# A change to a kernel

A Trainium2 kernel in raw Bass. Each change is traced through the code before it is run; then its result is given, and at the end why.

## The inputs

From the reference program:

~~~python
D_MODEL = 1024
BATCH = 1
SEQ = 512
DEPTH = 2
GRID_W = 64
CTX_LEN = 256
HEAD_DIM = 64
D_MIX = D_MODEL
W_SC = D_MIX // 4
W_CF = D_MIX // 4
W_GA = D_MIX // 4
W_WA = D_MIX - W_SC - W_CF - W_GA
N_HEADS_GA = W_GA // HEAD_DIM
N_KV_GA = N_HEADS_GA // 2
N_HEADS_WA = W_WA // HEAD_DIM
N_KV_WA = N_HEADS_WA // 2
SC_WIDTH = 3
CF_WIDTH = 31
WINDOW = 128
BLOCK = 128
ROPE_THETA = 10000.0
N_GROUPS = 4
N_PER_GROUP = 8
N_EXPERTS = N_GROUPS * N_PER_GROUP
TOP_K = 2
D_EXPERT = D_MODEL // 2
MOE_BLOCK = 128
NORM_EPS = 1e-6
NEG = -1e30
PROJ_SIZES = (W_SC, W_SC, W_SC, 2 * W_CF,
              W_GA, N_KV_GA * HEAD_DIM, N_KV_GA * HEAD_DIM,
              W_WA, N_KV_WA * HEAD_DIM, N_KV_WA * HEAD_DIM)
D_IN = sum(PROJ_SIZES)
kernel_name = 'hybrid_head_group_flow_block'
_drawn_inputs = setup_inputs
def setup_inputs(seed: int = 0) -> dict:
    key = jax.random.key(seed)
    ks = iter(jax.random.split(key, 27))
    L, D = DEPTH, D_MODEL
    def nrm(shape, scale):
        return jax.random.normal(next(ks), shape, jnp.float32) * scale
    def gain(shape):
        return 1.0 + nrm(shape, 0.05)
    return {
        'x': nrm((BATCH, SEQ, D), 1.0),
        'c': nrm((BATCH, D), 1.0),
        'ctx': nrm((BATCH, CTX_LEN, D), 1.0),
        'c_ctx': nrm((D,), 1.0),
        'mod_w': nrm((L, D, 6 * D), 0.5 * D ** -0.5),
        'mod_b': nrm((L, 6 * D), 0.02),
        'norm1_g': gain((L, D)),
        'norm2_g': gain((L, D)),
        'w_in': nrm((L, D, D_IN), D ** -0.5),
        'conv_a_w': nrm((L, SC_WIDTH, W_SC), SC_WIDTH ** -0.5),
        'conv_b_w': nrm((L, CF_WIDTH, W_CF), CF_WIDTH ** -0.5),
        'conv_b_b': nrm((L, W_CF), 0.02),
        'ln_b_g': gain((L, W_CF)),
        'ln_b_b': nrm((L, W_CF), 0.02),
        'qn_c_g': gain((L, HEAD_DIM)),
        'kn_c_g': gain((L, HEAD_DIM)),
        'qn_d_g': gain((L, HEAD_DIM)),
        'kn_d_g': gain((L, HEAD_DIM)),
        'sink_d': nrm((L, N_HEADS_WA), 0.5),
        'w_out': nrm((L, D_MIX, D), D_MIX ** -0.5),
        'rg_w': nrm((L, D, N_GROUPS), D ** -0.5),
        'rg_b': nrm((L, N_GROUPS), 0.01),
        're_w': nrm((L, D, N_EXPERTS), D ** -0.5),
        're_b': nrm((L, N_EXPERTS), 0.01),
        'e_gate': nrm((L, N_EXPERTS, D, D_EXPERT), D ** -0.5),
        'e_up': nrm((L, N_EXPERTS, D, D_EXPERT), D ** -0.5),
        'e_down': nrm((L, N_EXPERTS, D_EXPERT, D), D_EXPERT ** -0.5),
    }
def setup_inputs(seed=0):
    import zlib
    import numpy as np
    out = dict(_drawn_inputs(seed))
    spreads = {}
    factors = {'ctx': 2.824,
     'conv_b_b': 7.803,
     'ln_b_g': 5.269,
     'ln_b_b': 8.0,
     'qn_c_g': 8.0,
     'kn_c_g': 8.0,
     'qn_d_g': 8.0,
     'kn_d_g': 8.0,
     'sink_d': 8.0,
     'rg_b': 52.759,
     're_b': 6.211}
    for name, (base, spread) in spreads.items():
        noise = np.random.default_rng([zlib.crc32(name.encode()), seed]).standard_normal(out[name].shape)
        drawn = base * np.exp(spread * noise) if base else spread * noise
        out[name] = __import__('jax').numpy.asarray(drawn.astype(out[name].dtype))
    for name, factor in factors.items():
        out[name] = (out[name] * factor).astype(out[name].dtype)
    return out
~~~

## The kernel

This version passes the check below. Parts that the changes do not touch are left out, as marked.

~~~python
from contextlib import ExitStack
import concourse.bass as bass
from concourse import mybir
F32 = mybir.dt.float32
I32 = mybir.dt.int32
U32 = mybir.dt.uint32
ACT = mybir.ActivationFunctionType
ALU = mybir.AluOpType
AX = mybir.AxisListType
P = 128
D = 1024
KD = D // P
S = 512
C = 256
DEPTH = 2
XT, CT = S // P, C // P
NT = XT + CT
TOK = S + C
HD = 64
SCALE = HD ** -0.5
W_SC, W_CF, TAPS_A, TAPS_B = 256, 256, 3, 31
NG, NPG = 4, 8
NE = NG * NPG
DE = 512
B = 64
MAXB = NE + 2 * TOK // B
# ... lines 27 to 33 left out
for _name, _width in (("ident", P), ("ones", P), ("before", P), ("mask_prev", P), ("mask_next", P),
                      ("cos", XT * HD), ("sin", XT * HD), ("slot", 2 * B), ("limit", 2 * TOK // B // 2),
                      ("token", NT), ("slot_row", 1), ("half", 1), ("select", 2), ("eps", 1)):
# ... lines 37 to 49 left out
QKV_UNITS = 2 * NT
CONV_ORDER = (6, 7, 8, 9, 0, 1, 2, 3, 4, 5)
def steps_before_attention(layer):
    conv = [("conv", ct) for ct in CONV_ORDER]
    qkv = [("qkv", u) for u in range(QKV_UNITS)]
# ... lines 55 to 63 left out
MOD_FIRST = 4
MOD_CONV = MOD_FIRST + 11
# ... lines 66 to 76 left out
        if chunk_of(layer, step) not in chunks:
# ... lines 78 to 82 left out
def hybrid_flow_block(nc, x, ctx_tokens, conditions, consts, smalls, rows, w_mod, w_in, w_out, w_router,
                      e_gate, e_up, e_down, out):
    stack = ExitStack()
    with stack:
# ... lines 87 to 92 left out
        h2_dram = [nc.dram_tensor(f"h2_dram{l}", ((TOK, S)[l] * 2, D // 2), F32, kind="Internal").ap() for l in range(DEPTH)]
        y_dram = [nc.dram_tensor(f"y_dram{l}", ((2 * (TOK, S)[l] + B) * 2, D // 2), F32, kind="Internal").ap() for l in range(DEPTH)]
# ... lines 95 to 97 left out
        r2 = sb("r2", [P, 6144])
# ... lines 99 to 119 left out
        kT_pad = r1[:, 3072:6144].rearrange("p (g kv t) -> p g kv t", g=2, kv=2)
        h2T = r1[:, 0:2048].rearrange("p (b k t) -> p b k t", b=2, k=KD)
        h2_tok = r1[:, 2048:4096].rearrange("p (b n) -> p b n", b=2)
        scratch = r1[:, 4096:5120].rearrange("p (b n) -> p b n", b=2)
        catT = r2[:, :].rearrange("p (k t) -> p k t", k=8)
        glu_w = 15 + S + 15 + C + 15
        glu = r2[:, 3072:3072 + 2 * glu_w].rearrange("p (i t) -> p i t", i=2)
# ... lines 127 to 133 stand in the diff
        hid = r2[:, 1792:2048]
        hidT = r2[:, 2048:2304].rearrange("p (j h t) -> p j h t", j=2, h=2)
        y_rows = r2[:, 2560:3072]
        xn = r3[:, :].rearrange("p (i n) -> p i n", i=NT)
        v_tok = r3[:, 0:1536].rearrange("p (i n) -> p i n", i=NT)
        qT = r3[:, 1536:4608].rearrange("p (i t) -> p i t", i=4)
        kT = r3[:, 4608:6144].rearrange("p (i t) -> p i t", i=2)
# ... lines 141 to 147 left out
        y_pair = [v.rearrange("p (c n) -> p c n", c=2) for v in (
            r1[:, 2048:4096], r1[:, 4096:6144], r2[:, 0:2048], r2[:, 2048:4096], r2[:, 4096:6144], r3[:, 4096:6144])]
# ... lines 150 to 165 left out
        ident, ones = cst("ident"), cst("ones")
# ... lines 167 to 172 left out
        ps = stack.enter_context(nc.psum_tensor("ps", [P, 8, 512], F32))
        ps_flat = ps[:, :, :].rearrange("p b n -> p (b n)")
# ... lines 175 to 181 left out
        mod_rows, mod_turned, mod_ready = sem("mod_rows"), sem("mod_turned"), sem("mod_ready")
# ... lines 183 to 188 left out
        qk_scaled, qk_ready, qkT_psum, qkT_ready = sems("qk_scaled"), sems("qk_ready"), sems("qkT_psum"), sems("qkT_ready")
        conv_done, ln_psum, ln_centred, ln_sq = sems("conv_done"), sems("ln_psum"), sems("ln_centred"), sems("ln_sq")
        ln_stds, ln_done = sems("ln_stds"), sems("ln_done")
# ... lines 192 to 212 left out
        def streams_of(layer):
            return [(0, 0, S), (1, S, C)][:2 if layer == 0 else 1]
        def key_tiles(layer, group, i):
            if i >= XT:
                return 0, 0
            return (0, XT) if group == 0 else (max(i - 1, 0), min(i + 2, XT))
        def units_of(layer):
# ... lines 220 to 226 stand in the diff
        CONV_AT = {ct: n for n, ct in enumerate(CONV_ORDER)}
        VECTORS = [("g1", 16, g1_b), ("sh2", 24, sh2_b), ("amp2", None, amp2_b), ("g2", 40, g2_b)]
        def bc_list(layer):
            return [(n, m, dst, j) for n, m, dst in VECTORS for j, _, _ in streams_of(layer)]
        def bc_before(layer, name):
            return [v[0] for v in VECTORS].index(name) * len(streams_of(layer))
        def bc_bank(b):
            return 2 + 2 * (b % 2)
        block = stack.enter_context(nc.Block())
# ... lines 236 to 244 stand in the diff
            return ring[:, n % SLOTS, :].rearrange("p (k n) -> p k n", k=4)
        def loaded(n):
            return 16 * (n + 1)
        PAIR = 16 * 2 * 3
        @block.sync
        def _(sp):
            sp.dma_start(const[:, :], consts).then_inc(consts_in, 16)
# ... lines 252 to 270 left out
            def load_static(layer, j):
# ... lines 272 to 275 left out
                src = matrices[kind][m].rearrange("(k p) n -> p k n", p=P)[:, :, a:a + width]
                dst = slot_ap(n, width)
                before_first_half(n)
                sp.dma_start(dst[:, 0:4, :], src[:, 0:4, :]).then_inc(first_half, 16)
                before_second_half(n)
                sp.dma_start(dst[:, 4:8, :], src[:, 4:8, :]).then_inc(second_half, 16)
# ... lines 282 to 285 left out
            def load_expert(layer, j, e, n, turn):
                src = expert_part(layer, j, e)
# ... lines 288 to 294 left out
                sp.dma_start(dst[:, 0:half, :], src[:, 0:half, :]).then_inc(first_half, 16)
                sp.wait_ge(second_half, before)
                sp.dma_start(dst[:, half:, :], src[:, half:, :]).then_inc(second_half, 16)
# ... lines 298 to 319 left out
                            sp.reg_add(count, PAIR * pair, loaded(EXPERTS[layer] + 3 * odd + j - 1))
                            sp.wait_ge((gate_psum, up_psum, y_psum)[j][layer], end)
                            load_expert(layer, j, e, EXPERTS[layer] + 3 * odd + j, pair)
        @block.tensor
        def _(pe):
            def wait_chunk(n):
                pe.wait_ge(first_half, loaded(n))
                pe.wait_ge(second_half, loaded(n))
# ... lines 328 to 334 stand in the diff
                        mm = pe.matmul(ps[32 * g:32 * g + 32, mod_bank(n), :], cond[:, 2 * g + k, :], w[:, 2 * g + k, :],
                                       start=(k == 0), stop=(k == 1), tile_position=(0, 32 * g))
                mm.then_inc(mod_psum[n // 12], 1)
            def mod_turn(n):
                pe.wait_ge(mod_rows, n + 1)
                for t in range(4):
                    at = 8 * n + 2 * t
                    mm = pe.matmul(ps[:, turned_bank(n), at:at + 2], mod_row[:, t * P:(t + 1) * P], cst("select"),
                                   start=True, stop=True)
                mm.then_inc(mod_turned, 1)
            def h1_transposes(layer):
                pe.wait_ge(xn_ready[layer], NT)
                for k in range(KD):
# ... lines 348 to 350 left out
                    for i in range(NT):
                        mm = pe.transpose(ps_flat[:, (k % 2) * 1024 + i * P:(k % 2) * 1024 + (i + 1) * P],
                                          xn[:, i, k * P:(k + 1) * P], ident)
                    mm.then_inc(h1_psum[layer], 1)
            def conv_projection(layer, ct):
# ... lines 356 to 367 left out
                for j, t0, tn in streams_of(layer):
                    for k in range(KD):
                        mm = pe.matmul(ps[:, (ct % 2) * 2 + j, 0:tn], w[:, k, col:col + P],
                                       h1T[:, k, t0:t0 + tn], start=(k == 0), stop=(k == KD - 1))
                mm.then_inc(conv_psum[layer], 1)
            def qk_transposes(layer, u):
                i = u % NT
                pe.wait_ge(qk_ready[layer], u + 1)
                if u >= 2:
                    pe.wait_ge(qkT_ready[layer], u - 1)
                elif layer == 0:
                    pe.wait_ge(mod_rows, MOD_CONV)
                    pe.wait_ge(mod_ready, 3)
                for r in range(2 if is_full(layer, i) else 0):
                    pe.transpose(ps[:, 6 + u % 2, r * P:(r + 1) * P], qk[:, r * P:(r + 1) * P], ident)
                pe.transpose(ps[:, 6 + u % 2, 2 * P:3 * P], qk[:, 256:384], ident).then_inc(qkT_psum[layer], 1)
            def qkv_projection(layer, u):
# ... lines 385 to 389 left out
                    pe.wait_ge(qk_scaled[layer], u - 1)
                elif layer == 0 and u == 1:
                    pe.wait_ge(mod_rows, MOD_CONV)
                c0 = 0 if is_full(layer, i) else 256
                for k in range(KD):
                    mm = pe.matmul(ps[:, 4 + u % 2, c0:512], h1T[:, k, i * P:(i + 1) * P], slot_ap(n)[:, k, c0:512],
                                   start=(k == 0), stop=(k == KD - 1))
# ... lines 397 to 404 stand in the diff
                    src = catT[:, 2:4, :]
                else:
                    pe.wait_ge(ln_sq[layer], 2)
# ... lines 408 to 414 stand in the diff
                a, b = key_tiles(layer, group, i)
                w = (b - a) * P
                q = qT[:, group * 2 + r, i * P:(i + 1) * P]
# ... lines 418 to 425 stand in the diff
                    masks = []
                    if group == 1 and i > 0:
                        masks.append((512 - w, cst("mask_prev")))
                    if group == 1 and i < XT - 1:
                        masks.append((512 - P, cst("mask_next")))
                    pe.matmul(ps[:, bank, 512 - w:512], q, kT_pad[:, group, kv, a * P:b * P], start=True, stop=not masks)
                    for m, (at, mask) in enumerate(masks):
                        pe.matmul(ps[:, bank, at:at + P], ident, mask, start=False, stop=m == len(masks) - 1)
                pe.matmul(ps[:, bank + 1, 0:C], q, kT_pad[:, group, kv, S:TOK], start=True, stop=True).then_inc(s_psum[layer], 1)
            def attend(layer, u, unit, last_pT):
# ... lines 436 to 440 left out
                if last_pT:
                    pe.wait_ge(*last_pT)
                for n in range(len(tiles)):
                    at = 512 - w + n * P
                    mm = pe.transpose(ps_flat[:, 2048 + at:2048 + at + P], prob[:, u % 2, at:at + P], ident)
                mm.then_inc(pT_psum[layer], 1)
            def weigh(layer, pair, unit):
# ... lines 448 to 454 left out
                for n, t in enumerate(tiles):
                    at = 512 - w + n * P
                    for r in range(2):
                        mm = pe.matmul(ps[r * HD:(r + 1) * HD, 6 + pair % 2, 0:P],
                                       v_tok[:, t, group * P + kv * HD:group * P + (kv + 1) * HD],
                                       probT[:, r, at:at + P], start=(n == 0), stop=(n == len(tiles) - 1),
                                       tile_position=(0, r * HD))
                pe.wait_ge(inv_ready[layer], 2 * pair + 2)
                pe.transpose(ps[:, 6 + pair % 2, P:2 * P], inverse[:, pair % 2, :], ident).then_inc(o_psum[layer], 1)
# ... lines 464 to 481 stand in the diff
                    if u % 2:
                        weigh(layer, u // 2, unit)
                    last_pT = (pT_ready[layer], u + 1)
                pe.wait_ge(o_ready[layer], len(units) // 2)
                return last_pT
            def broadcast(layer, b):
                _, column, _, j = bc_list(layer)[b]
# ... lines 489 to 492 left out
                for k in range(KD):
                    value = amp[:, j, k:k + 1] if column is None else mod[:, layer, column + k, j:j + 1]
                    mm = pe.transpose(ps_flat[:, bc_bank(b) * 512 + k * P:bc_bank(b) * 512 + (k + 1) * P],
                                      value.to_broadcast([P, P]), ident)
                mm.then_inc(bc_psum[layer], 1)
            def h2_transposes(layer, i):
# ... lines 499 to 501 left out
                for k in range(KD):
                    mm = pe.transpose(ps_flat[:, 2048 + k * P:2048 + (k + 1) * P], h2_tok[:, i % 2, k * P:(k + 1) * P], ident)
                mm.then_inc(h2T_psum[layer], 1)
            def logits(layer, i):
# ... lines 506 to 508 left out
                for k in range(KD):
                    mm = pe.matmul(ps[:, 6, i * 36:(i + 1) * 36], h2T[:, i % 2, k, :], router_w[:, k, :],
                                   start=(k == 0), stop=(k == KD - 1))
                mm.then_inc(logit_psum[layer], 1)
            def out_projection(layer):
# ... lines 514 to 519 left out
                for u in range(2 * tiles):
# ... lines 521 to 528 left out
                    for k in range(8):
                        mm = pe.matmul(ps[:, u % 2, :], catT[:, k, i * P:(i + 1) * P], w[:, k, :],
                                       start=(k == 0), stop=(k == 7))
                    mm.then_inc(out_psum[layer], 1)
# ... lines 533 to 544 left out
            def ranks(layer):
# ... lines 546 to 548 left out
                pe.matmul(ps[:, 0, 0:tiles * NE], cst("before"), picked[:, 0:tiles, :], start=True, stop=False)
                for back in range(1, tiles):
                    pe.matmul(ps[:, 0, back * NE:tiles * NE], ones, picked[:, 0:tiles - back, :],
                              start=False, stop=back == tiles - 1)
                mm = pe.matmul(ps[:, 1, 0:tiles * NE], ones, picked[:, 0:tiles, :], start=True, stop=True)
                mm.then_inc(rank_psum[layer], 1)
            def lists(layer):
                n = 2 * tiles_of(layer)
                for a in range(n):
                    pe.wait_ge(onehots[layer], a + 1)
                    mm = pe.matmul(ps[:, 2, 0:B], part(2048, 12, 2 * B)[:, a, :], part(3584, 12, B)[:, a, :],
                                   start=(a == 0), stop=(a == n - 1))
                mm.then_inc(list_psum[layer], 1)
            def experts(layer):
                def in_transposes():
                    for j in range(4):
                        mm = pe.transpose(ps[:, 4, j * P:(j + 1) * P], xg[:, j * P:(j + 1) * P], ident)
                    mm.then_inc(xgT_psum[layer], 1)
                def side_by_side(bank, width, x, w, k, last):
                    for g in range(2):
                        mm = pe.matmul(ps[g * B:(g + 1) * B, bank, 0:width], x, w[:, k, g * width:(g + 1) * width],
                                       start=(k == 0), stop=(k == last), tile_position=(0, g * B))
                    return mm
                pe.wait_ge(gathered[layer], 16)
                in_transposes()
                with pe.Fori(0, NE // 2) as pair:
                    for odd in range(2):
# ... lines 576 to 579 left out
                        with pe.Fori(first, end) as q:
                            pe.wait_ge(xgT_ready[layer], q + 1)
                            pe.wait_ge(first_half, loaded(n) + PAIR * pair)
                            for k in range(KD):
                                if k == KD // 2:
                                    pe.wait_ge(second_half, loaded(n) + PAIR * pair)
                                mm = side_by_side(0, DE // 2, xgT[:, k % 4, k // 4, :], gate, k, KD - 1)
                            mm.then_inc(gate_psum[layer], 1)
                            pe.wait_ge(first_half, loaded(n + 1) + PAIR * pair)
                            for k in range(KD):
                                if k == KD // 2:
                                    pe.wait_ge(second_half, loaded(n + 1) + PAIR * pair)
                                mm = side_by_side(1, DE // 2, xgT[:, k % 4, k // 4, :], up, k, KD - 1)
                            mm.then_inc(up_psum[layer], 1)
# ... lines 594 to 596 left out
                            for j in range(2):
                                mm = pe.transpose(ps[:, 2, j * P:(j + 1) * P], hid[:, j * P:(j + 1) * P], ident)
                            mm.then_inc(hidT_psum[layer], 1)
# ... lines 600 to 602 left out
                            for k in range(4):
                                if k == 2:
                                    pe.wait_ge(second_half, loaded(n + 2) + PAIR * pair)
                                mm = side_by_side(3, D // 2, hidT[:, k % 2, k // 2, :], down, k, 3)
                            mm.then_inc(y_psum[layer], 1)
            pe.wait_ge(consts_in, 80)
            pe.wait_ge(cond_ready, 1)
            for layer in range(DEPTH):
                turned = None
                started = False
                for kind, n in steps_before_attention(layer):
                    if kind != "mod" and not started:
                        if turned is not None:
                            mod_turn(turned)
                            turned = None
                        h1_transposes(layer)
                        started = True
                    if kind == "conv":
# ... lines 621 to 626 stand in the diff
                    if kind == "mod":
                        if n == MOD_CONV:
                            pe.wait_ge(conv_act[layer], 8)
                            pe.wait_ge(conv_mul[layer], 2)
                        mod_sums(n)
                        turned = n
                if layer == 0:
                    pe.wait_ge(mod_ready, 4)
                last_pT = attention(layer)
                pe.wait_ge(*last_pT)
# ... lines 637 to 645 left out
        def _(ve):
            steps = [0]
            def own(ins):
                steps[0] += 1
                ins.then_inc(vec, 1)
            def settle(back=0):
                ve.wait_ge(vec, steps[0] - back)
            def amplitude(layer, name, column, before):
                for j in range(2):
                    ins = nc.vector.scalar_tensor_tensor(out=amp[:, j, :], in0=mod[:, layer, column:column + KD, j],
                                                         scalar=1.0, in1=sml(layer, name), op0=ALU.add, op1=ALU.mult)
                    ins.then_inc(amp_ready[layer], 1)
                ve.wait_ge(amp_ready[layer], before + 2)
            def mod_copy(layer, first, end, n, turned):
                ve.wait_ge(mod_turned, turned)
                bias = sml(layer, "mod_b")[:, 4 * first:4 * end].unsqueeze(2).to_broadcast([P, 4 * (end - first), 2])
                at = 8 * (12 * layer + first)
                nc.vector.tensor_tensor(mod[:, layer, 4 * first:4 * end, :],
                                        ps[:, n, at:at + 8 * (end - first)].rearrange("p (t j) -> p t j", j=2), bias,
                                        ALU.add).then_inc(mod_ready, 1)
# ... lines 666 to 672 left out
            def h1_context(layer):
                for k in range(KD):
                    ve.wait_ge(h1_psum[layer], k + 1)
                    nc.vector.tensor_scalar(h1T[:, k, S:TOK], ps[:, (k % 2) * 2 + 1, 0:C], amp[:, 1, k:k + 1],
                                            mod[:, layer, k, 1:2], ALU.mult, ALU.add).then_inc(h1_ctx[layer], 1)
            def clear_pads(layer):
                for pads in ((cx, (0, 1 + S, 2 + S + C), 1), (glu, (0, 15 + S, 30 + S + C), 15)):
                    for at in pads[1]:
                        ins = nc.vector.memset(pads[0][:, :, at:at + pads[2]], 0.0)
                ins.then_inc(pads_ready[layer], 1)
                ve.wait_ge(pads_ready[layer], 1)
            def conv_a_group(layer):
                w = sml(layer, "conv_a")
                for i in range(2):
                    ve.wait_ge(conv_act[layer], CONV_ACT[2 + i])
                    ve.wait_ge(conv_psum[layer], CONV_AT[4 + i] + 1)
                    for j, t0, tn in streams_of(layer):
                        at = t0 + 1 + j
                        ins = nc.vector.tensor_tensor(cx[:, i, at:at + tn], cx[:, i, at:at + tn],
                                                      ps[:, (i % 2) * 2 + j, 0:tn], ALU.mult)
                    ins.then_inc(conv_mul[layer], 1)
                for i in range(2):
                    ve.wait_ge(conv_mul[layer], i + 1)
                    for tap in range(TAPS_A):
                        for j, t0, tn in streams_of(layer):
                            src = cx[:, i, t0 + j + tap:t0 + j + tap + tn]
                            dst = conv_a[:, i, t0:t0 + tn]
                            wt = w[:, i * TAPS_A + tap:i * TAPS_A + tap + 1]
                            if tap == 0:
                                own(nc.vector.tensor_scalar(dst, src, wt, None, ALU.mult))
                            else:
                                own(nc.vector.scalar_tensor_tensor(out=dst, in0=src, scalar=wt, in1=dst,
                                                                   op0=ALU.mult, op1=ALU.add))
                        settle()
                    for j, t0, tn in streams_of(layer):
                        own(nc.vector.tensor_tensor(catT[:, i, t0:t0 + tn], catT[:, i, t0:t0 + tn],
                                                    conv_a[:, i, t0:t0 + tn], ALU.mult))
            def glu_product(layer):
                for i in range(2):
                    ve.wait_ge(conv_act[layer], CONV_ACT[8 + i])
                    for j, t0, tn in streams_of(layer):
                        at = t0 + 15 * (1 + j)
                        own(nc.vector.tensor_tensor(glu[:, i, at:at + tn], glu[:, i, at:at + tn],
                                                    catT[:, 2 + i, t0:t0 + tn], ALU.mult))
                settle()
            def conv_b_tap(layer, tap):
                w = sml(layer, "conv_b")
                ns = len(streams_of(layer))
                for i in range(2):
                    if tap:
                        settle(0 if tap == TAPS_B - 1 else ns)
                    for j, t0, tn in streams_of(layer):
                        src = glu[:, i, t0 + 15 * j + tap:t0 + 15 * j + tap + tn]
                        dst = catT[:, 2 + i, t0:t0 + tn]
                        wt = w[:, i * TAPS_B + tap:i * TAPS_B + tap + 1]
                        if tap == 0:
                            own(nc.vector.tensor_scalar(dst, src, wt, sml(layer, "conv_bias")[:, i:i + 1],
                                                        ALU.mult, ALU.add))
                            continue
                        ins = nc.vector.scalar_tensor_tensor(out=dst, in0=src, scalar=wt, in1=dst,
                                                             op0=ALU.mult, op1=ALU.add)
                        if tap == TAPS_B - 1:
                            ins.then_inc(conv_done[layer], 1)
                        else:
                            own(ins)
            def rotate(layer, u):
# ... lines 739 to 767 left out
                ins = nc.vector.tensor_tensor(heads[:, nh - 2:nh, :], heads[:, nh - 2:nh, :],
                                              gains[:, HD:2 * HD].unsqueeze(1).to_broadcast([P, 2, HD]), ALU.mult)
                if i >= XT:
                    ins.then_inc(qk_ready[layer], 1)
                    return
                own(ins)
# ... lines 774 to 786 left out
            def store_qk(layer, u):
                group, i = divmod(u, NT)
                ve.wait_ge(qkT_psum[layer], u + 1)
                bank = ps[:, 6 + u % 2, 0:384].rearrange("p (r t) -> p r t", r=3)
                if is_full(layer, i):
                    own(nc.vector.tensor_copy(qT[:, group * 2:group * 2 + 2, i * P:(i + 1) * P], bank[:, 0:2, :]))
                nc.vector.tensor_copy(kT[:, group, i * P:(i + 1) * P], bank[:, 2, :]).then_inc(qkT_ready[layer], 1)
            def ln_centre(layer):
# ... lines 795 to 801 stand in the diff
            def ln_scale(layer):
                n = S + (C if layer == 0 else 0)
                ve.wait_ge(ln_stds[layer], 1)
                own(nc.vector.reciprocal(ln_std[:, 0:n], ln_std[:, 0:n]))
                settle()
                for i in range(2):
                    nc.vector.tensor_tensor(catT[:, 2 + i, 0:n], catT[:, 2 + i, 0:n], ln_std[:, 0:n],
                                            ALU.mult).then_inc(ln_centred[layer], 1)
            def unit_max(layer, u, unit):
# ... lines 811 to 815 left out
                own(nc.vector.tensor_reduce(stat[:, u % 4, 3:4], ps_flat[:, base + 512 - w:base + TOK], AX.X, ALU.max))
                settle()
                if group == 0:
                    ins = nc.vector.tensor_scalar(stat[:, u % 4, 0:1], stat[:, u % 4, 3:4], -SCALE, None, ALU.mult)
                else:
                    h = 2 * kv + r
                    ins = nc.vector.tensor_scalar(stat[:, u % 4, 0:1], stat[:, u % 4, 3:4], -SCALE,
                                                  nsink[:, layer, h:h + 1], ALU.mult, ALU.min)
                ins.then_inc(neg_max[layer], 1)
# ... lines 825 to 835 left out
            def pair_out(layer, pair, unit):
                i, group, kv, _ = unit
                ve.wait_ge(o_psum[layer], pair + 1)
                own(nc.vector.tensor_copy(inv_rows[:, :], ps[:, 6 + pair % 2, P:2 * P]))
                settle()
                nc.vector.tensor_tensor(catT[:, 4 + 2 * group + kv, i * P:(i + 1) * P], ps[:, 6 + pair % 2, 0:P],
                                        inv_rows[:, :], ALU.mult).then_inc(o_ready[layer], 1)
            def attention(layer):
                units = units_of(layer)
# ... lines 845 to 854 stand in the diff
                    if u % 2 == 0 and u:
                        pair_out(layer, u // 2 - 1, units[u - 1])
                pair_out(layer, len(units) // 2 - 1, units[-1])
            def residual(layer, u):
                tiles = tiles_of(layer)
                c, i = divmod(u, tiles)
                j = 0 if i < XT else 1
# ... lines 862 to 1054 left out
            for layer in range(DEPTH):
                own(nc.vector.tensor_scalar(nsink[:, layer, :], row[:, layer, 4 * HD:4 * HD + 4], -1.0, None, ALU.mult))
                if layer == 0:
                    scale_tokens(layer)
                    mod_copy(0, 0, MOD_FIRST, turned_bank(0), MOD_FIRST)
# ... lines 1060 to 1064 left out
                    scale_tokens(layer)
                h1_context(layer)
                clear_pads(layer)
                glu_product(layer)
                for tap in range(TAPS_EARLY):
                    conv_b_tap(layer, tap)
                conv_a_group(layer)
                if layer == 0:
# ... lines 1073 to 1084 stand in the diff
                for u in range(2 * tiles):
                    if u > tiles:
                        norm2(layer, u - tiles - 1)
                    residual(layer, u)
                norm2(layer, tiles - 1)
                route(layer)
                experts(layer)
                for i in range(tiles):
                    combine(layer, i)
        @block.scalar
        def _(ac):
            steps = [0]
            def own(ins):
                steps[0] += 1
                ins.then_inc(act_step, 1)
            def settle():
                ac.wait_ge(act_step, steps[0])
            eps = cst("eps")
            def rms_of_tokens(layer):
# ... lines 1104 to 1117 left out
                nc.scalar.activation(rstd[:, :], ssq[:, :], ACT.Sqrt, bias=eps, scale=1.0 / D).then_inc(rms_std[layer], 1)
            def h1_latents(layer):
                for k in range(KD):
# ... lines 1121 to 1123 left out
                    nc.scalar.activation(h1T[:, k, 0:S], ps[:, (k % 2) * 2, :], ACT.Identity, bias=mod[:, layer, k, 0:1],
                                         scale=amp[:, 0, k:k + 1]).then_inc(h1_lat[layer], 1)
            def mod_sums(n):
# ... lines 1127 to 1129 left out
                nc.scalar.copy(mod_row[:, :], ps[:, mod_bank(n), :]).then_inc(mod_rows, 1)
            def conv_copies(layer, tiles):
                for ct in tiles:
# ... lines 1133 to 1136 left out
                    for j, t0, tn in streams_of(layer):
                        src = ps[:, i * 2 + j, 0:tn]
                        if ct < 2:
                            ins = nc.scalar.copy(catT[:, i, t0:t0 + tn], src)
                        elif ct < 4:
                            ins = nc.scalar.copy(cx[:, i, t0 + 1 + j:t0 + 1 + j + tn], src)
                        elif ct < 8:
                            ins = nc.scalar.copy(glu[:, i, t0 + 15 * (1 + j):t0 + 15 * (1 + j) + tn], src)
                        else:
                            ins = nc.scalar.activation(catT[:, 2 + i, t0:t0 + tn], src, ACT.Sigmoid)
                    ins.then_inc(conv_act[layer], 1)
            def qkv_copies(layer, u):
# ... lines 1149 to 1160 left out
                nc.scalar.activation(qk_std[:, h0:6], qk_sum[:, h0:6], ACT.Sqrt, bias=eps,
                                     scale=1.0 / HD).then_inc(qk_stds[layer], 1)
            def ln_squares(layer):
                n = S + (C if layer == 0 else 0)
                ac.wait_ge(ln_centred[layer], 1)
                for i in range(2):
                    nc.scalar.activation(square[:, i, 0:n], catT[:, 2 + i, 0:n], ACT.Square).then_inc(ln_sq[layer], 1)
# ... lines 1168 to 1174 stand in the diff
                for i in range(2):
                    ac.wait_ge(ln_centred[layer], i + 2)
                    nc.scalar.activation(catT[:, 2 + i, 0:n], catT[:, 2 + i, 0:n], ACT.Silu,
                                         bias=sml(layer, "ln_b")[:, i:i + 1],
                                         scale=sml(layer, "ln_g")[:, i:i + 1]).then_inc(ln_done[layer], 1)
            def unit_exp(layer, u, unit):
                i, group, kv, r = unit
# ... lines 1182 to 1189 left out
                nc.scalar.activation(prob[:, u % 2, 512 - w:TOK], ps_flat[:, base + 512 - w:base + TOK], ACT.Exp,
                                     bias=stat[:, u % 4, 0:1], scale=SCALE,
                                     accum_out=stat[:, u % 4, 1:2]).then_inc(exp_done[layer], 1)
                if group == 1:
                    h = 2 * kv + r
                    nc.scalar.activation(stat[:, u % 4, 2:3], row[:, layer, 4 * HD + h:4 * HD + h + 1], ACT.Exp,
                                         bias=stat[:, u % 4, 0:1]).then_inc(sink_exp[layer], 1)
            def unit_pT(layer, u, unit):
# ... lines 1198 to 1203 left out
                nc.scalar.copy(probT[:, u % 2, 512 - w:TOK], ps_flat[:, 2048 + 512 - w:2048 + TOK]).then_inc(pT_ready[layer], 1)
            def pad_keys(layer, group):
                ac.wait_ge(qkT_ready[layer], NT * (group + 1))
                ac.wait_ge(qkv_psum[layer], QKV_UNITS)
                ac.wait_ge(keys_zeroed[layer], 4)
                for half, kv in ((slice(0, HD), 0), (slice(HD, P), 1)):
                    nc.scalar.copy(kT_pad[half, group, kv, :], kT[half, group, :]).then_inc(keys_padded[layer], 1)
            def attention(layer):
                units = units_of(layer)
                pad_keys(layer, 0)
                unit_exp(layer, 0, units[0])
# ... lines 1215 to 1228 stand in the diff
                    ac.wait_ge(bc_psum[layer], b + 1)
                    at = bc_bank(b) * 512
                    if dst is g2_b:
                        ac.wait_ge(logit_psum[layer], tiles_of(layer))
                    nc.scalar.copy(dst[:, j, :], ps_flat[:, at:at + 1024]).then_inc(bc_ready[layer], 1)
            def norm2(layer, i):
                tiles = tiles_of(layer)
# ... lines 1236 to 1241 left out
                nc.scalar.activation(rstd[:, i:i + 1], ssq[:, i:i + 1], ACT.Sqrt, bias=eps, scale=1.0 / D).then_inc(rms_std[layer], 1)
            def store_h2T(layer, i):
# ... lines 1244 to 1246 left out
                nc.scalar.copy(h2T[:, i % 2, :, :].rearrange("p k t -> p (k t)"), ps_flat[:, 2048:3072]).then_inc(h2T_ready[layer], 1)
# ... lines 1248 to 1272 left out
            for layer in range(DEPTH):
                rms_of_tokens(layer)
                started = False
                for kind, n in steps_before_attention(layer):
                    if kind == "mod":
                        mod_sums(n)
                        continue
                    if not started:
                        h1_latents(layer)
                        started = True
                    if kind == "conv" and n in CONV_ACT:
# ... lines 1284 to 1289 stand in the diff
                for i in range(tiles):
                    norm2(layer, i)
                    if i >= 1:
                        store_h2T(layer, i - 1)
                store_h2T(layer, tiles - 1)
                store_broadcasts(layer, bc_before(layer, "g2"), len(bc_list(layer)))
                ac.wait_ge(route_ask[layer], 1)
                nc.scalar.activation(part(1092, NT, NG + 1)[:, 0:tiles, :], part(1062, NT, NG + 1)[:, 0:tiles, :],
# ... lines 1298 to 1303 left out
        def _(po):
# ... lines 1305 to 1308 left out
            for layer in range(DEPTH):
# ... lines 1310 to 1313 left out
                po.wait_ge(qkv_psum[layer], QKV_UNITS)
# ... lines 1315 to 1371 left out
def shape_constants():
# ... lines 1373 to 1380 left out
    put("ones", 1.0)
# ... lines 1382 to 1399 left out
    put("eps", EPS)
# ... lines 1401 to 1411 left out
    for layer in range(DEPTH):
# ... lines 1413 to 1438 left out
~~~

## The check

Each version is built for the chip and then run in the instruction-level simulator with its race detector on. The run must end, and the outputs must be finite and agree with the reference within bounds. A version can fail by a data race, a semaphore race, a deadlock, NaN or inf, wrong values, a read of memory that it has not written, or a refusal by the build. The simulator fills memory that was never written with NaN and refuses most reads of bytes that still belong to an earlier tile.

## Change 1, to the kernel above

~~~diff
--- before.py
+++ after.py
@@ -127,7 +127,7 @@
         square = r2[:, 3072:3072 + 1536].rearrange("p (i t) -> p i t", i=2)
         qk = r2[:, 4704:5088]
         qk_tmp = r2[:, 5088:5472]
-        ln_std = r2[:, 4704:4704 + TOK]
+        ln_std = r2[:, 3072:3072 + TOK]
         xg = r2[:, 0:512]
         xgT = r2[:, 1024:1536].rearrange("p (j h t) -> p j h t", j=4, h=2)
         silu = r2[:, 1536:1792]
@@ -220,7 +220,7 @@
             return [(i, g, kv, r) for i in range(tiles_of(layer)) for g in range(2) for kv in range(2) for r in range(2)]
         def is_full(layer, i):
             return layer == 0 or i < XT
-        LN_MEAN, LN_VAR = 1, 2
+        LN_MEAN, LN_VAR = 7, 9
         TAPS_EARLY = 24
         CONV_ACT = {ct: n + 1 for n, ct in enumerate(CONV_ORDER[:8])}
         CONV_MUL = {4: 1, 5: 2}
@@ -236,9 +236,9 @@
         def chunk_index(layer, step):
             return FIRST[layer] + CHUNKS[layer].index(chunk_of(layer, step))
         def mod_bank(n):
-            return 5 + n % 2 if n < MOD_CONV else n % 2
+            return 5 + n % 2 if n < MOD_CONV else 0
         def turned_bank(n):
-            return 7 if n < MOD_CONV else 2
+            return 7 if n < MOD_CONV else 1
         def slot_ap(n, width=512):
             return ring[:, n % SLOTS, 0:8 * width].rearrange("p (k n) -> p k n", k=8)
         def down_ap(n):
@@ -328,7 +328,7 @@
             def mod_sums(n):
                 wait_chunk(chunk_index(0, ("mod", n)))
                 if n >= 2:
-                    pe.wait_ge(mod_rows, n - 1)
+                    pe.wait_ge(mod_rows, n - 1 if n <= MOD_CONV else n)
                 w = slot_ap(chunk_index(0, ("mod", n)))
                 for k in range(2):
                     for g in range(4):
@@ -397,8 +397,6 @@
                 mm.then_inc(qkv_psum[layer], 1)
                 if u >= 1:
                     qk_transposes(layer, u - 1)
-                if u == QKV_UNITS - 1:
-                    qk_transposes(layer, u)
             def ln_sums(layer, which):
                 if which == 0:
                     pe.wait_ge(conv_done[layer], 2 * len(streams_of(layer)))
@@ -408,7 +406,7 @@
                     src = square
                 for j, t0, tn in streams_of(layer):
                     for i in range(2):
-                        mm = pe.matmul(ps[:, 4 + j, 0:tn], ones, src[:, i, t0:t0 + tn], start=(i == 0), stop=(i == 1))
+                        mm = pe.matmul(ps[:, 2 + j, 0:tn], ones, src[:, i, t0:t0 + tn], start=(i == 0), stop=(i == 1))
                 mm.then_inc(ln_psum[layer], 1)
             def scores(layer, u, unit):
                 i, group, kv, r = unit
@@ -418,8 +416,6 @@
                 bank = (u % 2) * 2
                 if u >= 2:
                     pe.wait_ge(exp_done[layer], u - 1)
-                if u == 4:
-                    pe.wait_ge(qkT_ready[layer], QKV_UNITS)
                 if u == 0 or u == 4:
                     pe.wait_ge(keys_padded[layer], 2 * (group + 1))
                 if w:
@@ -464,18 +460,13 @@
             def attention(layer):
                 units = units_of(layer)
                 pe.wait_ge(qkT_ready[layer], NT)
+                pe.wait_ge(ln_stds[layer], 1)
                 scores(layer, 0, units[0])
                 scores(layer, 1, units[1])
+                qk_transposes(layer, QKV_UNITS - 1)
+                pe.wait_ge(qkT_ready[layer], QKV_UNITS)
                 last_pT = None
                 for u, unit in enumerate(units):
-                    if u == LN_MEAN:
-                        pe.wait_ge(*last_pT)
-                        ln_sums(layer, 0)
-                        last_pT = (ln_centred[layer], 1)
-                    if u == LN_VAR:
-                        pe.wait_ge(*last_pT)
-                        ln_sums(layer, 1)
-                        last_pT = (ln_stds[layer], 1)
                     attend(layer, u, unit, last_pT)
                     if u + 2 < len(units):
                         scores(layer, u + 2, units[u + 2])
@@ -621,6 +612,8 @@
                         conv_projection(layer, n)
                     if kind == "qkv":
                         qkv_projection(layer, n)
+                        if n in (LN_MEAN, LN_VAR):
+                            ln_sums(layer, 0 if n == LN_MEAN else 1)
                     if turned is not None:
                         mod_turn(turned)
                         turned = None
@@ -795,7 +788,7 @@
                 ve.wait_ge(ln_psum[layer], 1)
                 for i in range(2):
                     for j, t0, tn in streams_of(layer):
-                        ins = nc.vector.scalar_tensor_tensor(out=catT[:, 2 + i, t0:t0 + tn], in0=ps[:, 4 + j, 0:tn],
+                        ins = nc.vector.scalar_tensor_tensor(out=catT[:, 2 + i, t0:t0 + tn], in0=ps[:, 2 + j, 0:tn],
                                                              scalar=-1.0 / W_CF, in1=catT[:, 2 + i, t0:t0 + tn],
                                                              op0=ALU.mult, op1=ALU.add)
                 ins.then_inc(ln_centred[layer], 1)
@@ -845,10 +838,6 @@
                 unit_max(layer, 0, units[0])
                 unit_max(layer, 1, units[1])
                 for u, unit in enumerate(units):
-                    if u == LN_MEAN:
-                        ln_centre(layer)
-                    if u == LN_VAR:
-                        ln_scale(layer)
                     if u + 2 < len(units):
                         unit_max(layer, u + 2, units[u + 2])
                     unit_sum(layer, u, unit)
@@ -1073,12 +1062,16 @@
                     mod_copy(0, MOD_FIRST, 12, turned_bank(MOD_FIRST), MOD_CONV)
                     mod_copy(1, 0, MOD_CONV - 12, turned_bank(MOD_FIRST), MOD_CONV)
                 for u in range(QKV_UNITS):
+                    if layer == 0 and u == QKV_UNITS - 1:
+                        mod_copy(1, MOD_CONV - 12, 12, turned_bank(MOD_CONV), 24)
                     rotate(layer, u)
                     if TAPS_EARLY + u < TAPS_B:
                         conv_b_tap(layer, TAPS_EARLY + u)
                     store_qk(layer, u)
-                if layer == 0:
-                    mod_copy(1, MOD_CONV - 12, 12, turned_bank(MOD_CONV), 24)
+                    if u == LN_MEAN:
+                        ln_centre(layer)
+                    if u == LN_VAR:
+                        ln_scale(layer)
                 amplitude(layer, "norm2", 4 * KD, 2)
                 attention(layer)
                 tiles = tiles_of(layer)
@@ -1168,7 +1161,7 @@
             def ln_roots(layer):
                 n = S + (C if layer == 0 else 0)
                 ac.wait_ge(ln_psum[layer], 2)
-                nc.scalar.activation(ln_std[:, 0:n], ps_flat[:, 2048:2048 + n], ACT.Sqrt, bias=eps,
+                nc.scalar.activation(ln_std[:, 0:n], ps_flat[:, 1024:1024 + n], ACT.Sqrt, bias=eps,
                                      scale=1.0 / W_CF).then_inc(ln_stds[layer], 1)
             def ln_silu(layer):
                 n = S + (C if layer == 0 else 0)
@@ -1215,14 +1208,9 @@
                 unit_exp(layer, 1, units[1])
                 pad_keys(layer, 1)
                 for u, unit in enumerate(units):
-                    if u == LN_MEAN:
-                        ln_squares(layer)
-                    if u == LN_VAR:
-                        ln_roots(layer)
                     unit_pT(layer, u, unit)
                     if u + 2 < len(units):
                         unit_exp(layer, u + 2, units[u + 2])
-                ln_silu(layer)
             def store_broadcasts(layer, first, end):
                 for b in range(first, end):
                     _, _, dst, j = bc_list(layer)[b]
@@ -1284,6 +1272,12 @@
                         conv_copies(layer, [n])
                     if kind == "qkv":
                         qkv_copies(layer, n)
+                        if n == LN_MEAN + 1:
+                            ln_squares(layer)
+                        if n == LN_VAR:
+                            ln_roots(layer)
+                        if n == LN_VAR + 1:
+                            ln_silu(layer)
                 attention(layer)
                 store_broadcasts(layer, 0, bc_before(layer, "g2"))
                 tiles = tiles_of(layer)
~~~

### Trace

1. The diff, hunk by hunk.
- `ln_std` moves from r2 columns 4704..5472 to 3072..3840.
- `LN_MEAN, LN_VAR` go from 1, 2 (attention units) to 7, 9 (qkv steps).
- For n >= MOD_CONV = 15, `mod_bank` becomes 0 and `turned_bank` becomes 1; the `mod_rows` wait becomes n for n > 15.
- `qkv_projection` loses the transpose of unit 11; `attention` on PE does it after scores 0 and 1, then waits `qkT_ready` 12. The same wait in `scores(4)` goes.
- `ln_sums` writes banks 2 and 3; `ln_centre` and `ln_roots` read there.
- PE attention gains a wait on `ln_stds` 1 and loses the LN calls.
- The LN calls join the qkv steps on PE, VectorE and ScalarE.
- `mod_copy(1, 3, 12, ...)` moves ahead of `rotate(0, 11)`.

2. The bytes of `ln_std`. `glu_w` = 15+512+15+256+15 = 813, so `glu` spans 3072..4698. `square` spans 3072..4608 and `qk`, `qk_tmp` span 4704..5472. The old place would have met `qk`, live in the qkv loop; the new one does not. It lies on `square`, which PE reads in `ln_sums(1)`. `ln_roots` writes only after `ac.wait_ge(ln_psum[layer], 2)`, incremented by the last of those matmuls, and TensorE matmuls complete in program order. Closed.

3. Does `square` overwrite live `glu`? The last tap is 30 = TAPS_EARLY + 6, so it runs at u = 6. `ln_sums(0)` waits `conv_done` of 4 in layer 0 and 2 in layer 1, all the increments of tap 30. ScalarE squares follow `ln_centred` 1, hence those taps. Could unprinted scratch of `qkv_copies` or `rotate` lie in 3072..4608? `glu` itself is live there at u = 0..6 while the same functions run, so scratch of every u cannot be there.

4. `catT` slice k = 4 is also 3072..3840, and `pair_out(0)` writes it. On VectorE that follows `ln_scale`. The chain also goes through semaphores: the last `ln_scale` increments `ln_centred` to 3, `ln_silu` waits it, ScalarE then does attention, `exp_done` feeds PE, and `o_psum` feeds `pair_out`. The write follows all reads of `ln_std`.

5. Banks 2 and 3. Earlier users are the conv projections at `(ct % 2) * 2 + j`; the last on 2 and 3 is ct = 5, read by `conv_a_group`. That group precedes taps 24..30 on VectorE and waits its own `conv_mul`, so `conv_done` implies the reads are over. ScalarE's reads of ct = 3 precede ct 5's multiply through `conv_act` 8. If qkv 7 came before a conv step the waits could not be met, but PE already needs `rotate(0)`, after `conv_a_group`, for the transposes inside qkv 1. The order is therefore conv first.

6. Between the two sums: `ln_centre` reads banks 2 and 3; `ln_sums(1)` rewrites them after `ln_sq` 2, which follows `ln_centred` 1. `ln_roots` reads ps_flat 1024..1792, which is bank 2 whole and 256 of bank 3: exactly what layer 0 wrote. Layer 1 reads only 512. `scores(1)` next writes banks 2 and 3, after `pe.wait_ge(ln_stds[layer], 1)`. No two engines share these banks unordered.

7. Banks 0 and 1 for modulation. `mod_sums(15)` waits `conv_act` 8 and `conv_mul` 2, so both are free. `mod_sums(16)` waits `mod_rows` 16, meaning chunk 15's copy out of bank 0 is done; chunk 23 waits 23. In the loop `mod_turn(turned)` precedes `mod_sums(n)`, so that wait is already satisfied. Turned columns run from 8*15 = 120 to 192 in bank 1, and `mod_copy(1, 3, 12, 1, 24)` reads from 8*(12+3) = 120 for 72 columns. Each turned product is a single start-and-stop matmul, so clearing the bank's bits loses no partial sum. In `mod_sums` the four groups sit in four quadrants, whose zero regions the Trainium skill's PSUM page keeps separate.

8. Does `scores(0)` strike bank 0 or 1 early? In layer 0 PE waits `mod_ready` 4 first: copies counted 1, 2, 3 earlier and the moved one is the fourth. Bank 0's last copy is covered by `mod_turn(23)` waiting `mod_rows` 24. In layer 1 there is no modulation, and `conv_done` behind `ln_stds` covers the conv reads.

9. Deadlock at qkv 7..8. PE runs projection 7 with transposes 6, then `ln_sums(0)`; tap 30 lies between `rotate(6)` and `store_qk(6)`, so it needs nothing later. VectorE's `store_qk(7)` waits `qkT_psum` 8, produced in projection 8, which follows `ln_sums(0)`. Then `ln_centre` finds `ln_psum` 1. ScalarE does copies 8 and then squares, waiting `ln_centred` 1. No circle.

10. At qkv 9: projection 9 holds transposes 8, needing `rotate(8)`, which follows `ln_centre` and needs copies 8, both earlier. `ln_sums(1)` waits `ln_sq` 2; ScalarE does these before any modulation copy between 8 and 9, and before copies 9. `ln_roots` after copies 9 finds `ln_psum` 2. VectorE's `ln_scale` follows `store_qk(9)`, fed by projection 10, itself after `ln_sums(1)`. `ln_silu` after copies 10 waits `ln_centred` 2 and 3. The omitted head of `qkv_copies` is unchanged; nothing printed makes it need a later rotation.

11. At the end, `mod_copy` waits `mod_turned` 24 before `rotate(11)`. Would PE need `rotate(11)` first? Projection 11 now only transposes unit 10; unit 11 waits until attention. The loop has no turn after its end, so the last modulation chunk is turned by a following qkv step at the latest. Had transposes of 11 stayed in projection 11, a circle was possible; the removal opens it.

12. Attention start. `scores(0)` needs `keys_padded` 2, from `pad_keys(0)`, needing `qkT_ready` 6, `qkv_psum` 12 and `keys_zeroed` 4: none needs unit 11's transpose. PE then transposes 11 into bank 7 after `qk_ready` 12 and `qkT_ready` 10; VectorE stores it, giving 12. Only then does VectorE reach `unit_max(0)`, which `scores(0)` and `scores(1)` did not await. ScalarE's `pad_keys(1)` wants 12 after exponentials 0 and 1; `scores(4)` still waits `keys_padded` 4.

13. Removed waits: `attend(0)` and `attend(1)` use banks 4 and 5. LN no longer touches them, and `last_pT` becomes (`pT_ready`, 1) for u = 1. The qkv reads of banks 4 and 5 precede `exp_done` through ScalarE order and `neg_max`. `weigh` in bank 7 follows the `qkT_ready` 12 wait. `qk` is read by transposes 11 before any `pair_out` in slice k = 6, since `store_qk(11)` waits them.

14. Arithmetic and operands: the mean, square, root, reciprocal and silu sequence is unchanged. `ln_centre` has one PSUM input, which the skill's PSUM page allows. `reciprocal` in place is settled through `vec` before use, and `ln_scale` reads centred values through the `ln_stds` chain.

15. Forecast: no fault found. The riskiest new access is the pair of score writes over banks 1..3 just vacated by LN and modulation; `pe.wait_ge(ln_stds[layer], 1)` and `pe.wait_ge(mod_ready, 4)` close it. The remaining doubt lies in omitted lines of `qkv_copies` and `rotate`. The version should pass.

Verdict before the run: it passes the check (chance of passing: 88 in 100).

### Result

The version passed the check.

## Why change 1 passed

A near version deadlocked:

~~~text
DeadlockException: Deadlock detected!
simulate(): machine quiescent with 14 timeline(s) still parked — deadlock:
  Core 0: PE waits for DVE, DVE waits for PE.
  The program has branches, so an instruction said to be still to come may never run.
  Core 0: PE is stuck at I-1310 (EventSemaphore, just before kernel.py:427): mod_ready (Sem111) is 3 and must be >= 4. DVE I-4475 (TensorTensor, kernel.py:661) would add 1, but comes 2 instructions after I-4472, where DVE is stuck.
  Core 0: DVE is stuck at I-4472 (TensorCopy, kernel.py:790): qkT_psum0 (Sem142) is 11 and must be >= 12. PE I-1319 (Matmult, kernel.py:383) would add 1, but comes 8 instructions after I-1310, where PE is stuck.
[cut]
~~~

From that version to this one (the hunks that bear on the fault; 13 others are left out):

~~~diff
--- before.py
+++ after.py
@@ -1072,10 +1063,14 @@
                     mod_copy(1, 0, MOD_CONV - 12, turned_bank(MOD_FIRST), MOD_CONV)
                 for u in range(QKV_UNITS):
+                    if layer == 0 and u == QKV_UNITS - 1:
+                        mod_copy(1, MOD_CONV - 12, 12, turned_bank(MOD_CONV), 24)
                     rotate(layer, u)
                     if TAPS_EARLY + u < TAPS_B:
                         conv_b_tap(layer, TAPS_EARLY + u)
                     store_qk(layer, u)
-                if layer == 0:
-                    mod_copy(1, MOD_CONV - 12, 12, turned_bank(MOD_CONV), 24)
+                    if u == LN_MEAN:
+                        ln_centre(layer)
+                    if u == LN_VAR:
+                        ln_scale(layer)
                 amplitude(layer, "norm2", 4 * KD, 2)
                 attention(layer)
~~~

The order of three things is the tightest point: PE's wait `pe.wait_ge(mod_ready, 4)`, unit 11's transposes, and the VectorE copy that makes `mod_ready` 4. PE meets the wait before `attention(layer)`. `qk_transposes(layer, QKV_UNITS - 1)` now comes after it, behind `scores(layer, 0, ...)` and `scores(layer, 1, ...)`. So the fourth increment must not depend on `store_qk(0, 11)`.

The line that ensures this is `if layer == 0 and u == QKV_UNITS - 1:` with its `mod_copy`, placed before `rotate`. The copy needs only `mod_turned` 24, which PE reaches inside its step loop.

The near version kept that `mod_copy` after the qkv loop. Its message shows the circle: PE at I-1310 with `mod_ready` 3 of 4, DVE at I-4472 (a `store_qk` copy) with `qkT_psum0` 11 of 12. The missing increment, I-4475, is 2 instructions later on DVE; the missing transpose, I-1319, is 8 later on PE.

The kernel before the change also had the copy after the loop, but `if u == QKV_UNITS - 1: qk_transposes(layer, u)` issued unit 11's transposes before PE's wait. The deciding rule comes from the code and the message: each engine stays at an unmet wait and never reaches the later instruction.

On a chip. No chip run of this version is shown, and a pass in the simulator leaves that open.

The trace in hindsight. The forecast was right. Steps 8, 11 and 12 together close the deciding risk: the moved copy is the fourth `mod_ready` increment, it precedes `rotate(11)`, and the first scores need no transpose of unit 11. The trace never joined them into the circle that the near version hit. Step 11 credits the removal with opening a circle but omits that the removal needs the early copy.

Step 15: "score writes over banks 1..3" is false. `bank = (u % 2) * 2` gives units 0 and 1 banks 0 to 3, and modulation used bank 0 as well.

Step 3's scratch argument and step 11's place for the last turn rest on left-out lines. The result settles both, and the doubt about `qkv_copies` and `rotate`, for the simulator only.

To carry over. When a producer step is moved behind a wait on its own engine, follow the partner engine from that wait's increment backwards, and check that no instruction queued before the increment needs the moved step.
